# A change to a kernel

A Trainium2 kernel in Tile. Each change is traced through the code before it is run; then its result is given, and at the end why.

## The inputs

From the reference program:

~~~python
D_MODEL = 1024
BATCH = 1
SEQ = 2048
DEPTH = 1
CHUNK = 64
MEM_LEN = 256
FOX_HEADS = 8
FOX_HEAD_DIM = 64
FOX_WIDTH = FOX_HEADS * FOX_HEAD_DIM
POOL_WIDTH = D_MODEL - FOX_WIDTH
POOL_WINDOWS = (2, 4, 8, 16)
POOL_GROUPS = len(POOL_WINDOWS)
POOL_GROUP_DIM = POOL_WIDTH // POOL_GROUPS
IN_COLS = 3 * FOX_WIDTH + POOL_WIDTH + FOX_HEADS
MEM_HEADS = 4
MEM_HEAD_DIM = 128
MEM_WIDTH = MEM_HEADS * MEM_HEAD_DIM
D_FF = ((-(-8 * D_MODEL // 3) + 255) // 256) * 256
Q_BLOCK = 128
EPS = 1e-6
kernel_name = "fox_pool_hybrid_encoder"
_drawn_inputs = setup_inputs
def setup_inputs(seed: int = 0) -> dict:
    key = jax.random.key(seed)
    ks = jax.random.split(key, 24)
    f32 = jnp.float32
    D = D_MODEL
    def nrm(k, shape, fan_in):
        return jax.random.normal(k, shape, f32) * (fan_in ** -0.5)
    def gain(k, shape):
        return 1.0 + 0.05 * jax.random.normal(k, shape, f32)
    return {
        "x": jax.random.normal(ks[0], (BATCH, SEQ, D), f32),
        "mem": jax.random.normal(ks[1], (BATCH, MEM_LEN, D), f32),
        "g_mix": gain(ks[2], (DEPTH, D)),
        "w_in": nrm(ks[3], (DEPTH, D, IN_COLS), D),
        "b_forget": 3.0 + 0.5 * jax.random.normal(ks[4], (DEPTH, FOX_HEADS), f32),
        "g_q_fox": gain(ks[5], (DEPTH, FOX_HEAD_DIM)),
        "g_k_fox": gain(ks[6], (DEPTH, FOX_HEAD_DIM)),
        "w_pool": nrm(ks[7], (DEPTH, POOL_GROUPS, POOL_GROUP_DIM, POOL_GROUP_DIM), POOL_GROUP_DIM),
        "pool_scale": gain(ks[8], (DEPTH, POOL_WIDTH)),
        "w_out": nrm(ks[9], (DEPTH, D, D), D),
        "g_mem_q": gain(ks[10], (DEPTH, D)),
        "g_mem_kv": gain(ks[11], (DEPTH, D)),
        "w_mem_q": nrm(ks[12], (DEPTH, D, MEM_WIDTH), D),
        "w_mem_kv": nrm(ks[13], (DEPTH, D, 2 * MEM_WIDTH), D),
        "g_q_mem": gain(ks[14], (DEPTH, MEM_HEAD_DIM)),
        "g_k_mem": gain(ks[15], (DEPTH, MEM_HEAD_DIM)),
        "w_mem_out": nrm(ks[16], (DEPTH, MEM_WIDTH, D), MEM_WIDTH),
        "g_ffn": gain(ks[17], (DEPTH, D)),
        "w_gate_up": nrm(ks[18], (DEPTH, D, 2 * D_FF), D),
        "w_down": nrm(ks[19], (DEPTH, D_FF, D), D_FF),
    }
def setup_inputs(seed=0):
    import zlib
    import numpy as np
    out = dict(_drawn_inputs(seed))
    spreads = {}
    factors = {'g_q_fox': 6.075,
     'g_k_fox': 5.966,
     'g_mem_q': 8.0,
     'g_mem_kv': 8.0,
     'g_q_mem': 8.0,
     'g_k_mem': 8.0,
     'g_ffn': 8.0}
    for name, (base, spread) in spreads.items():
        noise = np.random.default_rng([zlib.crc32(name.encode()), seed]).standard_normal(out[name].shape)
        drawn = base * np.exp(spread * noise) if base else spread * noise
        out[name] = __import__('jax').numpy.asarray(drawn.astype(out[name].dtype))
    for name, factor in factors.items():
        out[name] = (out[name] * factor).astype(out[name].dtype)
    return out
~~~

## The kernel

This version passes the check below. Parts that the changes do not touch are left out, as marked.

~~~python
from contextlib import ExitStack
import concourse.bass as bass
import concourse.tile as tile
from concourse import mybir
from concourse.masks import make_identity
from concourse._compat import with_exitstack
F32 = mybir.dt.float32
F32R = mybir.dt.float32r
AF = mybir.ActivationFunctionType
ALU = mybir.AluOpType
AX = mybir.AxisListType
PSUM = bass.MemoryType.PSUM
DRAM = bass.MemoryType.DRAM
P = 128
S = 2048
D = 1024
KD = D // P
# ... lines 18 to 21 left out
POOLW = D - FOXW
NG = 4
MEM = 256
MH = 4
MW = MH * P
# ... lines 27 to 34 left out
def block_kernel(ctx: ExitStack, tc: tile.TileContext, x, xT, memT, cols, rows, w_qkvf, w_p, w_pool, w_out,
                 w_mem_q, w_mem_kv, w_mem_out, w_gu, w_down, g_ffn_row, out):
# ... lines 37 to 39 left out
    act, dve, pool, pe, sp = nc.scalar, nc.vector, nc.gpsimd, nc.tensor, nc.sync
    def opened(stack, name, bufs=1, **kw):
        return stack.enter_context(tc.tile_pool(name=name, bufs=bufs, reuse_waits="tile", **kw))
    def f(ap):
        return ap.bitcast(F32)
# ... lines 45 to 49 left out
    def sub_hi(lo, src, hi, eng=None):
        (eng or dve).tensor_tensor(out=lo, in0=src, in1=f(hi), op=ALU.subtract)
    def mm3(ps, st, mv, first, last, goes_on=False):
        (sh, sl), (mh, ml) = st, mv
# ... lines 54 to 58 left out
            pool.tensor_scalar(out=ms, in0=ms, scalar1=inv_n, scalar2=EPS, op0=ALU.mult, op1=ALU.add)
        else:
            pool.tensor_scalar(out=ms, in0=ms, scalar1=EPS, scalar2=None, op0=ALU.add)
        n = ms.shape[-1]
        pool.tensor_tensor(out=outp, in0=ms, in1=mhalf[:, :n], op=ALU.pow)
    cst = opened(ctx, "cst")
    dr = opened(ctx, "dr", space=DRAM)
    colt = cst.tile([P, 32], F32, name="colt")
    sp.dma_start(colt[:], cols)
    rowt = cst.tile([P, 200], F32, name="rowt")
    g_mix, g_mem_q, g_mem_kv = (colt[:, 8 * i:8 * i + 8] for i in range(3))
    pscale, gq_mem, gk_mem = colt[:, 24:28], colt[:, 28:29], colt[:, 29:30]
    gqf, gkf, bfor = rowt[:, 0:64], rowt[:, 64:128], rowt[:, 128:136]
    pinv = rowt[:, 136:200].rearrange("p (g t) -> p g t", g=NG)
    ident = cst.tile([P, P], F32, name="ident")
    make_identity(nc, ident[:])
    ones = cst.tile([P, P], F32, name="ones")
    pool.memset(ones[:], 1.0)
    gffn = cst.tile([P, KD], F32, name="gffn")
    mhalf = cst.tile([P, 16], F32, name="mhalf")
    pool.memset(mhalf[:], -0.5)
    gqs = rowt[:, :128].rearrange("p (a d) -> p a d", a=2)
    identr = cst.tile([P, P], F32R, name="identr")
    gqm = cst.tile([P, 1], F32, name="gqm")
    def more_constants():
        dve.tensor_copy(identr[:], ident[:])
        dve.tensor_scalar(out=gqf, in0=gqf, scalar1=-(DH ** -0.5), scalar2=None, op0=ALU.mult)
        dve.tensor_scalar(out=gqm[:], in0=gq_mem, scalar1=P ** -0.5, scalar2=None, op0=ALU.mult)
    rstd = cst.tile([P, NT], F32, name="rstd")
    qkT = [dr.tile([4, P, S], F32, name=f"qkT{n}") for n in range(2 * H // 4)]
    vd = dr.tile([H, P, NT, P], F32, name="vd")
    cd = dr.tile([P, P], F32, name="cd")
    ld = [dr.tile([P, 4], F32, name=f"ld{n}") for n in range(4 * H)]
    mkvd = dr.tile([4, P, 1024], F32, name="mkvd")
# ... lines 93 to 100 stand in the diff
    hpa = opened(hps, "hpa")
    def slab(n, pl=None, dt=F32):
        n = ("qs", "kh", "kl", "cb")[n]
        return (pl or hpa).tile([P, S], dt, tag=n, name=n, bufs=1)
    xstack, lstack = ExitStack(), ExitStack()
    zp = opened(lstack, "zp")
    fl = zp.tile([P, H, NT], F32, name="fl")
    xp = opened(xstack, "xp", side="right")
    class Slots:
        def __init__(self, pl, shape, name, n):
            self.pl, self.shape, self.name = pl, shape, name
            self.free = list(range(n))
        def take(self, dt):
            n = self.free.pop(0)
            return n, self.pl.tile(self.shape, dt, tag=f"{self.name}{n}", name=f"{self.name}{n}", bufs=1)
    xsl = Slots(xp, [P, 2, B], "xl", 9)
    xlow = []
    def x_load(b, src=xTk, qs=range(4)):
        while len(xlow) > 4:
            xsl.free.append(xlow.pop(0))
        tiles = []
        for q in qs:
            n, raw = xsl.take(F32)
            sp.dma_start(raw[:], src[:, 2 * q:2 * q + 2, b * B:(b + 1) * B])
            tiles.append((n, raw))
        return tiles
    def x_split(tiles, part=None, qs=range(4), join=True):
        for q in qs:
            n, raw = tiles[q]
            hi = xp.tile([P, 2, B], F32R, tag="xhi", name="xhi", bufs=8)
            act.copy(hi[:], raw[:])
            if part is not None:
                sq = xp.tile([P, 2, B], F32, tag="xsq", name="xsq", bufs=2)[:] if q else part
                act.activation(sq, raw[:], AF.Square, scale=1.0 / 32.0)
# ... lines 135 to 140 left out
            xsl.free.append(n)
            xlow.append(m)
            tiles[q] = hi, lo
    def x_part(tiles, k):
        return tuple(t_[:, k % 2] for t_ in tiles[k // 2])
    def x_parts(tiles):
        return tuple(zip(*(x_part(tiles, k) for k in range(KD))))
    def split_gain(hi, lo, raw, gain):
        act.activation(hi, raw, AF.Copy, scale=gain)
        dve.scalar_tensor_tensor(out=lo, in0=raw, scalar=gain, in1=f(hi), op0=ALU.mult, op1=ALU.subtract)
    def split(hi, lo, raw, gain=None, eng=None):
        if gain is None:
            act.copy(hi, raw)
            sub_hi(lo, raw, hi, eng)
        else:
            split_gain(hi, lo, raw, gain)
    whi = [None] * KD
    wlo = [None] * KD
    wph = [None] * KD
    wpl = [None] * KD
    HIS = 16
    with ExitStack() as c0:
# ... lines 163 to 172 left out
        def token_rstd(ssp, outp):
            ms = xp.tile([P, 2], F32, tag="ms", name="ms", bufs=2)
# ... lines 175 to 180 left out
        kv = [[kvp.tile([P, MW], F32, name=f"kv{m}{a}") for a in range(2)] for m in range(2)]
        wk = [None] * KD
        wsl = Slots(wa, [P, WP], "wl", KD)
        w_raw = [None] * KD
        def w_in_hi(k, dt):
            return wa.tile([P, WP], dt, tag=f"wh{k}", name=f"wh{k}", bufs=1)
        def load_kv(k):
            wk[k] = w_in_hi(k, F32)[:, :2 * MW]
            sp.dma_start(wk[k], w_mem_kv[k * P:(k + 1) * P, :])
        def split_kv(k):
            t_ = slab(k % 3, dt=F32R)
            hi, lo = t_[:, :2 * MW], t_[:, 2 * MW:]
            w_ = MW if k == 0 else 2 * MW
            for c in range(0, 2 * MW, w_):
                split(hi[:, c:c + w_], lo[:, c:c + w_], wk[k][:, c:c + w_], g_mem_kv[:, k:k + 1])
            return hi, lo
        def load_w_in(k):
            n, raw = wsl.take(F32) if k < KD - 1 else (None, slab(3))
            w_raw[k] = n, raw[:, :QKVF]
            sp.dma_start(w_raw[k][1], w_qkvf[k * P:(k + 1) * P, :])
        def split_w_in(k):
# ... lines 202 to 204 left out
            split(whi[k], wlo[k], raw, g_mix[:, k:k + 1])
            wsl.free.append(n)
# ... lines 207 to 216 left out
        mpart = xp.tile([P, 2, B], F32, tag="part", name="part", bufs=1)
        mr = cst.tile([P, 2], F32, name="mr")
        for k in range(KD):
# ... lines 220 to 222 left out
            elif k < 4:
# ... lines 224 to 230 left out
            for m in range(2):
                ms_ = slice(m * P, (m + 1) * P)
                for a in range(2):
                    as_ = slice(a * MW, (a + 1) * MW)
                    mm3(kv[m][a][:], (mh[:, ms_], ml[:, ms_]), (wh[:, as_], wl[:, as_]), k == 0, k == KD - 1)
            if k < 4:
                load_kv(k + 4)
            if k == 1:
                sp.dma_start(rowt[:], rows.partition_broadcast(P))
                load_w_in(0)
            if k == 3:
                for c in range(1, KD):
# ... lines 243 to 247 left out
            if k == 5:
                part = xp.tile([P, 2, B], F32, tag="part", name="part", bufs=1)
                x_split(xt, part[:])
        split_w_in(1)
        sp.dma_start(gffn[:], g_ffn_row.rearrange("(k p) -> p k", p=P))
        mks_ = [slab(n, dt=F32R)[:].rearrange("p (a c) -> p a c", a=2) for n in (2, 0)]
        mkv = [t_[:, a] for t_ in mks_ for a in range(2)]
        mkh, mkl = (t_.rearrange("p (h m) -> p h m", h=MH) for t_ in mkv[:2])
        mvh, mvl = (t_.rearrange("p (m c) -> p m c", m=2) for t_ in mkv[2:])
        mks, msk = ([zp.tile([P, MH, P], F32, tag="st", name="mks", bufs=4) for _ in range(2)] for _ in range(2))
# ... lines 258 to 260 left out
        for n in range(2, 4):
            sp.dma_start(mkvd[n], f(mkv[n]))
        kvs.close()
        def mem_key_norms():
            for m in range(2):
                act.activation(msk[m][:], mks[m][:], AF.Square)
                ms = zp.tile([P, MH], F32, tag="mkms", name="mkms", bufs=2)
                dve.tensor_reduce(out=ms[:], in_=msk[m][:], axis=AX.X, op=ALU.add)
                rk = zp.tile([P, MH], F32, tag="mkr", name="mkr", bufs=2)
# ... lines 270 to 272 left out
        def mem_keys():
# ... lines 274 to 279 left out
            for n in range(2):
                sp.dma_start(mkvd[n], f(mkv[n]))
        with ExitStack() as c1:
            zpp = opened(xstack, "zpp", space=PSUM)
            def project(i, j, hs, ls, ns, k_outer=False):
                zps = {n: zpp.tile([P, ZC[n + 1] - ZC[n]], F32, tag="z", name="zps", bufs=4) for n in ns}
                ts = slice(j * P, (j + 1) * P)
                for k, n in ([(k, n) for k in range(KD) for n in ns] if k_outer else [(k, n) for n in ns for k in range(KD)]):
                    sl = slice(ZC[n], ZC[n + 1])
                    mm3(zps[n][:], (hs[k][:, ts], ls[k][:, ts]), (whi[k][:, sl], wlo[k][:, sl]), k == 0, k == KD - 1)
# ... lines 290 to 296 left out
            for k in range(2, KD):
# ... lines 298 to 301 left out
            def normed_heads(i, z):
# ... lines 303 to 307 left out
                sp.dma_start(vd[:, :, i, :].rearrange("h p c -> p h c"), vq[:, :1024].rearrange("p (h c) -> p h c", h=H))
# ... lines 309 to 312 left out
                ms = zp.tile([P, 2 * H], F32, tag="zms", name="zms", bufs=2)
                dve.tensor_reduce(out=ms[:], in_=qf, axis=AX.X, op=ALU.add)
                rq = zp.tile([P, 2 * H], F32, tag="zrq", name="zrq", bufs=2)
# ... lines 316 to 330 left out
            def split_heads(*st):
                gained_heads(*st)
                return head_parts(*st)
            def to_heads(i, zr, qs):
                for q in qs:
                    st = zp.tile([P, 4, P], F32, tag="st", name="st", bufs=4)
# ... lines 337 to 340 left out
                    act.copy(st[:], tp[:])
                    sp.dma_start(qkT[q][:, :, i * P:(i + 1) * P].rearrange("h p t -> p h t"), st[:])
            wp = opened(lstack, "wp")
            def project_p(hs, ls, zs, ks, gs=range(NG)):
                per = NG // len(zs)
                for k, g in ([(k, g) for k in ks for g in gs] if per == 1 else
                             [(k, g) for g in gs for k in ks]):
                    mm3(zs[g // per][:, g % per], (wph[k][:, g * P:(g + 1) * P], wpl[k][:, g * P:(g + 1) * P]),
                        (hs[k], ls[k]), k == 0, k == KD - 1)
            def put_w_p(pl, k):
                wph[k] = pl.tile([P, POOLW], F32R, name=f"wph{k}")
                wpl[k] = pl.tile([P, POOLW], F32R, name=f"wpl{k}")
            def load_w_p(k):
                if k < NPRE:
                    raw = zp.tile([P, 4, P], F32, tag="st", name="wpr", bufs=4)
                else:
                    raw = xp.tile([P, 2, B], F32, tag="xsq" if k == NPRE else "part", name="wpr",
                                  bufs=2 if k == NPRE else 1)
                w_raw[k] = raw[:].rearrange("p a c -> p (a c)")
                sp.dma_start(w_raw[k], w_p[k * P:(k + 1) * P, :])
            def split_w_p(k):
                split(wph[k][:], wpl[k][:], w_raw[k], g_mix[:, k:k + 1])
            def stat_diag(b):
                diag = xp.tile([P, 2, B], F32, tag="xsq", name="diag", bufs=2)[:, 0].rearrange("p (j t) -> p j t", j=2)
# ... lines 365 to 372 left out
            def stat_rows(rbp):
                rb = xp.tile([P, 2, B], F32, tag="xsq", name="rbs", bufs=2)[:, 0]
                act.copy(rb, rbp[:])
                return rb
            def columns(b, zs, rb, prev):
                pT = pt.tile([P, NG, HIS + B], F32, tag="pT", name="pT", bufs=2)
# ... lines 379 to 382 left out
                per = NG // len(zs)
                for i, z in enumerate(zs):
# ... lines 385 to 387 left out
            def cumulated():
                HN = H * NT
                cp = lambda n: pt.tile([P, HN], F32, name=n)
                utri, e, mn = cp("utri"), cp("fe"), cp("fmin")
                pool.affine_select(out=utri[:], in_=ones[:], pattern=[[1, P]], compare_op=ALU.is_ge, fill=0.0, base=0,
                                   channel_multiplier=-1)
                flv = fl[:].rearrange("p h i -> p (h i)")
                dve.tensor_scalar(out=mn[:], in0=flv, scalar1=0.0, scalar2=None, op0=ALU.min)
                dve.scalar_tensor_tensor(out=e[:], in0=mn[:], scalar=2.0, in1=flv, op0=ALU.mult, op1=ALU.subtract)
                act.activation(e[:], e[:], AF.Exp)
                act.activation(e[:], e[:], AF.Ln, bias=ones[:, 0:1], scale=1.0)
                dve.tensor_tensor(out=e[:], in0=mn[:], in1=e[:], op=ALU.subtract)
                yield
                tots = pt.tile([P, H, NT], F32, name="tots")
                car = pt.tile([P, H, NT], F32, name="car")
                tot = tpp.tile([P, HN], F32, tag="ss", name="tot", bufs=1)
                pe.matmul(tot[:], lhsT=ones[:], rhs=e[:], start=True, stop=True)
                dve.tensor_copy(tots[:].rearrange("p h i -> p (h i)"), tot[:])
                pool.memset(car[:], 0.0)
                for i in range(1, NT):
                    dve.tensor_tensor(out=car[:, :, i:i + 1], in0=car[:, :, i - 1:i], in1=tots[:, :, i - 1:i], op=ALU.add)
                yield
                loc = tpp.tile([P, HN], F32, tag="ss", name="loc", bufs=1)
                pe.matmul(loc[:], lhsT=utri[:], rhs=e[:], start=True, stop=True)
                dve.tensor_tensor(out=e[:], in0=loc[:], in1=car[:].rearrange("p h i -> p (h i)"), op=ALU.add)
                yield
                ctp = tpp.tile([P, P], F32, tag="ss", name="ctp", bufs=1)
                pe.transpose(ctp[:], e[:], ident[:])
                dve.tensor_copy(mn[:], ctp[:])
                sp.dma_start(cd[:], mn[:])
                yield
            NPRE = 6
            NB = S // B
            zr, st_ = None, None
            for b in range(NB):
                hs, ls = x_parts(xt)
                for j in range(2):
# ... lines 425 to 433 stand in the diff
                    if i == 0:
                        zps = zps0
                    else:
                        zps = project(i, j, hs, ls, range(1))
                        if i > 1:
                            to_heads(i - 2, zr, (3,))
                        else:
                            mem_keys()
                        if j == 0:
                            ssp = token_sums(part)
                        zps.update(project(i, j, hs, ls, range(1, 4)))
                        zr = split_heads(*st_)
# ... lines 446 to 455 stand in the diff
                        to_heads(i - 1, zr, range(3))
                    st_ = normed_heads(i, z)
                    if j == 0:
                        if b + 1 < NB:
                            part = xp.tile([P, 2, B], F32, tag="part", name="part", bufs=1)
                            x_split(xt, part[:])
                        else:
# ... lines 463 to 468 stand in the diff
            project_p(*nxt, zs, range(NPRE))
            was.close()
            wp2 = opened(xstack, "wp2", side="right")
            wq_ = opened(xstack, "wo_pool", side="right")
            pt = opened(xstack, "pt", side="right")
            xt = x_load(1)
            for k in range(NPRE, KD):
                put_w_p(wp2, k)
                split_w_p(k)
            cum = cumulated()
            next(cum)
            gained_heads(*st_)
            raw_pool = zp.tile([P, NG, P], F32, tag="st", name="wr", bufs=4)
            sp.dma_start(raw_pool[:], w_pool.rearrange("g c d -> c g d"))
            x_split(xt, qs=range(2))
            wop_raw = []
            for g in range(NG):
                wop_raw.append(pt.tile([P, D], F32, tag="xr", name="wr", bufs=4))
                sp.dma_start(wop_raw[g][:], w_out[FOXW + g * P:FOXW + (g + 1) * P, :])
            project_p(*nxt, zs, range(NPRE, KD))
            pT = columns(0, zs, rb, None)
            x_split(xt, qs=range(2, 4))
            zr = head_parts(*st_)
            first.__exit__(None, None, None)
    cdr = cd[:].rearrange("(h i) t -> h (i t)", h=H)
    def load_values(h):
        v = hp.tile([P, NT, P], F32R, tag="v", name="v", bufs=2)
        sp.dma_start(f(v[:]), vd[h])
        return v
    def load_head(h, pl, queue=sp):
        qs, kh, kl = (slab(n, pl, F32R) for n in range(3))
        cb = slab(3, pl)
        queue.dma_start(f(qs[:]), qkT[h // 4][h % 4])
        for a in range(2):
# ... lines 503 to 506 left out
    with xstack:
        def split_part(pl, raw, name):
            hi = pl.tile([P, 512], F32R, name=name + "h")
            lo = pl.tile([P, 512], F32R, name=name + "l")
            split(hi[:], lo[:], raw)
            return hi, lo
        wpT = [wp2.tile([P, NG, P], F32R, name=f"wpT{c}") for c in "hl"]
        def turn_w_pool():
            tp = tpp.tile([P, NG, P], F32, tag="tp", name="tp", bufs=3)
            for g in range(NG):
                pe.transpose(tp[:, g], raw_pool[:, g], ident[:])
            for g in range(NG):
                split_gain(wpT[0][:, g], wpT[1][:, g], tp[:, g], pscale[:, g:g + 1])
        def fold_w_pool():
            for a in range(2):
                for g in range(NG):
# ... lines 523 to 525 left out
                    split(hi[:], lo[:], ps[:])
        def windows(b, pT):
            cur = pT
            mixed = pt.tile([P, NG, B], F32, tag="mixed", name="mixed")
            for st in range(NG):
                sh = 1 << st
                lead = 2 * sh - 1
                nx = pt.tile([P, NG, HIS + B], F32, tag=f"s{st % 2}", name=f"s{st}")
                dve.tensor_tensor(out=nx[:, st:, lead:], in0=cur[:, st:, lead:],
                                   in1=cur[:, st:, lead - sh:HIS + B - sh], op=ALU.add)
                dve.scalar_tensor_tensor(out=mixed[:, st], in0=nx[:, st, HIS:], scalar=1.0 / (2 * sh),
                                         in1=pT[:, st, HIS:], op0=ALU.mult, op1=ALU.subtract)
                if b == 0:
                    dve.tensor_tensor(out=mixed[:, st, :HIS], in0=nx[:, st, HIS:2 * HIS], in1=pinv[:, st],
                                      op=ALU.mult)
                    dve.tensor_tensor(out=mixed[:, st, :HIS], in0=mixed[:, st, :HIS], in1=pT[:, st, HIS:2 * HIS],
# ... lines 542 to 544 left out
        def mixed_parts(mixed):
            mxh = pt.tile([P, NG, B], F32R, tag="mxh", name="mxh", bufs=2)
            mxl = pt.tile([P, NG, B], F32R, tag="mxl", name="mxl", bufs=2)
# ... lines 548 to 550 left out
        def out_pool(b, mxh, mxl):
            for j in range(2):
                i = 2 * b + j
                ts = slice(j * P, (j + 1) * P)
                if b < NB - 1:
                    xr = pt.tile([P, D], F32, tag="xr", name="xr", bufs=4)[:]
                    sp.dma_start(xr, x[i * P:(i + 1) * P, :])
                else:
                    xr = x_last[:, j]
                for a in range(2):
                    ps = tpp.tile([P, 512], F32, tag="tp", name="oo", bufs=3)
                    for g in range(NG):
                        mm3(ps[:], (mxh[:, g, ts], mxl[:, g, ts]), (wop[g, a][0][:], wop[g, a][1][:]),
                            g == 0, g == NG - 1)
                    as_ = slice(a * 512, (a + 1) * 512)
                    dve.tensor_tensor(out=xr[:, as_], in0=ps[:], in1=xr[:, as_], op=ALU.add)
                (pool if b < NB - 1 else sp).dma_start(h1d[i][:], xr)
        with in_order():
            mixed, mxs, wop = {}, {}, {}
            for n in range(NB + 2):
                if 0 < n < NB:
                    hs, ls = nxt
                    zs = [zpp.tile([P, 2, B], F32, tag="z", name="zp", bufs=4) for _ in range(2)]
                    project_p(hs, ls, zs, range(KD), range(2))
# ... lines 575 to 579 left out
                    project_p(hs, ls, zs, range(KD), range(2, 4))
                    if n + 1 < NB:
                        xt = x_load(n + 1)
                        x_split(xt)
                    pT = columns(n, zs, rb, pT)
                    if n + 1 < NB:
                        rb = stat_rows(rbp)
                    if n <= 3:
                        next(cum)
                if n + 1 < NB:
                    nxt = x_parts(xt)
                if n == 5:
                    head0 = load_head(0, hpa)
                if n == NB:
                    lstack.close()
                    hp = opened(hps, "hp")
                    x_last = hp.tile([P, 2, D], F32, tag="v", name="xr", bufs=2)
                    sp.dma_start(x_last[:], x[(NT - 2) * P:, :].rearrange("(j p) c -> p j c", p=P))
                    v0 = load_values(0)
                if n == 2:
                    fold_w_pool()
                if n - 2 >= 0:
                    out_pool(n - 2, *mxs.pop(n - 2))
                if 0 <= n - 1 < NB:
                    mxs[n - 1] = mixed_parts(mixed.pop(n - 1))
                if n == 0:
                    rb = stat_rows(stat_bcast(stat_diag(1)))
                if n + 2 < NB:
                    diag = stat_diag(n + 2)
                if n < NB:
                    mixed[n] = windows(n, pT)
                if n == 1:
                    for a in range(2):
                        for g in range(NG):
                            wop[g, a] = split_part(wq_, wop_raw[g][:, a * 512:(a + 1) * 512], f"wop{g}{a}")
    LEAD, LAG = 22, 3
# ... lines 616 to 622 stand in the diff
        c = (wdp.tile([P, NT, P], F32R, tag="wd", name="v", bufs=1) if i == 1 else
             hp.tile([P, NT, P], F32R, tag="v", name="v", bufs=2))
        cats[i] = c[:, :NG], c[:, NG:2 * NG], f(c[:, 2 * NG:3 * NG])
        sp.dma_start(cats[i][2], catT[i // 4][:, i % 4 * P:(i % 4 + 1) * P].rearrange("(k p) t -> p k t", p=P))
    def split_cat(i):
        hi, lo, raw = cats[i]
        dve.tensor_copy(hi, raw)
        sub_hi(lo, raw, hi)
    with ExitStack() as c0:
        spool = opened(c0, "spool")
        tpool = opened(c0, "tpool")
        sps = opened(c0, "sps", space=PSUM)
        tps = opened(c0, "tps", space=PSUM)
        aps = opened(c0, "aps", space=PSUM)
        due = []
        def later(n, fn):
            due.append([n, fn])
        def tick():
            for e_ in due:
                e_[0] -= 1
            for e_ in [e_ for e_ in due if e_[0] <= 0]:
                due.remove(e_)
                e_[1]()
        def row_tile(b, g, dt):
            n, w_ = f"s{b}g{g}", min(1024, 512 * (b + 1) - 1024 * g)
            t_ = spool.tile([P, 4 * w_ + 2], dt, tag=n, name=n, bufs=1)
            if dt == F32R:
                dve.memset(f(t_[:, 4 * w_:]), 0.0)
            return t_[:, :4 * w_].rearrange("p (q c) -> p q c", q=4)
        def score_items(unit):
            h, b = unit["u"]
            qs, kh, kl, cb, v = unit["head"]
            unit["l"] = l = tpool.tile([P, 4, 2], F32, tag="l", name="l", bufs=4)
            pool.memset(l[:], 0.0)
            unit["exps"] = [[], []]
            tiles = [row_tile(b, g, F32) for g in range(b // 2 + 1)]
            for q in range(4):
                i = 4 * b + q
                n = (i + 1) * P
                s = [t_[:, q] for t_ in tiles]
# ... lines 663 to 667 left out
                for c in range(b + 1):
# ... lines 669 to 672 left out
                    for a, kk in enumerate((kh, kl)):
# ... lines 674 to 677 left out
                    if c == b:
                        ng = mx[:, 4:5] if b else mx[:, 0:1]
                        if b:
                            later(3, lambda mx=mx, ng=ng: dve.tensor_reduce(out=ng, in_=mx[:, :b + 1], axis=AX.X,
                                                                             op=ALU.min))
                        def expo(s=s, l=l, q=q, ng=ng, n=n, g=0):
                            v_ = s[g][:, :min(1024, n - 1024 * g)]
                            unit["exps"][g].append(act.activation(v_, v_, AF.Exp, bias=ng, scale=-1.0,
                                                                  accum_out=l[:, q, g:g + 1]))
                        later(EX, expo)
                        if n > 1024:
                            later(EX + X2, lambda expo=expo: expo(g=1))
                    yield True
            later(EX + X2 + INV, lambda: inverse(unit))
        def inverse(unit):
# ... lines 693 to 696 left out
            def turned_over():
                dve.reciprocal(li[:], li[:])
                sp.dma_start(ld[4 * h + b], li[:])
                later(BACK - RECIP, lambda: inverse_back(unit))
            later(RECIP, turned_over)
        def inverse_back(unit):
            h, b = unit["u"]
            unit["lb"] = lbs = tpool.tile([P, 512], F32, tag="lbs", name="lbs", bufs=3)
            sp.dma_start(lbs[:], ld[4 * h + b].rearrange("t q -> (t q)").partition_broadcast(P))
        def finish(unit, acc):
# ... lines 707 to 713 left out
            later(SCALE, lambda: scale(unit, fo))
        def scale(unit, fo):
# ... lines 716 to 720 left out
            (sp if h < H - 1 else pool).dma_start(cat, fo[:DH])
            if h < H - 1:
                later(ADDED, lambda: pool.dma_start(cat, fo[DH:], accum_op=ALU.add))
        nchunk = [0]
        def value_items(unit):
# ... lines 726 to 742 left out
            for j in range(nk):
# ... lines 744 to 748 left out
                qa = min(q0, 2)
                tp = tps.tile([P, 512], F32, tag="tp", name="tp", bufs=3)
                for q in range(q0, 4):
                    t_ = turned(tp[:, q * P:(q + 1) * P], rows[:, q, j % 8 * P:(j % 8 + 1) * P])
                    if j % 8 == 0:
                        needs(t_, exps[q])
                ph = tpool.tile([P, 512], F32R, tag="ph", name="ph", bufs=5)
                pl = tpool.tile([P, 512], F32R, tag="pl", name="pl", bufs=5)
                if qa < q0:
                    for t_ in (ph, pl):
                        pool.memset(f(t_[:, qa * P:q0 * P]), 0.0)
                sl = slice(q0 * P, 512)
                nchunk[0] += 1
                lag = LAG
                if nchunk[0] % SHARE == 0 and 0 < j < nk - 4 and not (h == H - 1 and b >= 2):
                    lag += 2
                    pf = tpool.tile([P, 512], F32, tag="pf", name="pf", bufs=2)
                    act.copy(pf[:], tp[:])
                    pool.tensor_tensor(out=ph[:], in0=pf[:], in1=ones[:, 0:1].to_broadcast([P, 512]), op=ALU.mult)
                    sub_hi(pl[:], pf[:], ph[:], pool)
                else:
                    act.copy(ph[:, sl], tp[:, sl])
                    sub_hi(pl[:, sl], tp[:, sl], ph[:, sl])
                wait.append([lag, (j, qa, ph, pl)])
                step()
                yield True
            def drain():
                step(True)
                finish(unit, acc)
            later(2, drain)
        heads = {0: (*head0, v0)}
        units = [dict(u=(h, b)) for h in range(H) for b in range(NT // 4)]
        def halves(pl):
            t_ = [slab(n, pl, F32R) for n in range(4)]
            return [(t_[n // 4][:, n % 4 * 512:(n % 4 + 1) * 512], t_[2 + n // 4][:, n % 4 * 512:(n % 4 + 1) * 512])
# ... lines 784 to 802 stand in the diff
                if b == 1 and h + 1 < H:
                    heads[h + 1] = load_head(h + 1, (hpa, hpb)[(h + 1) % 2])
                elif b == 1:
                    load_w_of()
                if b == 3 and h + 1 < H:
                    heads[h + 1] += (load_values(h + 1),)
                un["head"] = heads[h]
                yield from score_items(un)
            load_cat(0)
            later(4, lambda: split_cat(0))
            load_w_q()
        def all_values():
            for un in units:
                yield from value_items(un)
        with in_order(EN.DVE, EN.Activation):
            sg, vg = all_scores(), all_values()
            lead, more = 0, True
            while True:
                if more and lead < LEAD:
                    n = next(sg, None)
                    more = n is not None
                    lead += more
                else:
                    n = next(vg, None)
                    if n is None:
                        break
                    lead -= 1
# ... lines 830 to 837 stand in the diff
        return v_[:, :w]
    def turn(bank, src, n, hi, lo, gain=None, after=None):
        for q in range(0, n, 4):
            tp = bank()
            for e_ in range(4):
                if after is None:
                    pe.transpose(tp[:, e_], src[:, q + e_], ident[:])
                else:
                    needs(turned(tp[:, e_], src[:, q + e_]), after)
            if gain is None:
                act.copy(hi(q), tp[:])
                sub_hi(lo(q), tp[:], hi(q))
            else:
                act.activation(hi(q), tp[:], AF.Copy, scale=gain)
                dve.scalar_tensor_tensor(out=lo(q), in0=tp[:], scalar=gain, in1=f(hi(q)), op0=ALU.mult,
                                         op1=ALU.subtract)
    FT = 512
    hTd = [dr.tile([KD, P, FT], F32, name=f"hTd{n}") for n in range(S // FT)]
    actd = [[dr.tile([P, FT], F32, name=f"act{t}b{n}") for n in range(S // FT)] for t in range(NF)]
    SLABS = ("x11", "x12", "s2", "s1")
    NK = NF // 2
    wsum = [{f"t{n}": dr.tile([P, FT], F32, name=f"wt{n}k{k}") for n in range(1, 5)} for k in range(NK)]
    act_sum = [[{f"s{n}": dr.tile([P, FT], F32, name=f"as{n}k{k}p{p_}") for n in range(1, 5)} for k in range(NK)]
               for p_ in range(2)]
    late_d = {op: [dr.tile([P, FT], F32, name=f"{op}d{j}") for j in range(4)] for op in ("s3", "s4")}
    ops = {}
    def slab_op(op):
        n = SLABS.index(op)
        hi, lo = (slab(2 * (n % 2) + c, (hpa, hpb)[n // 2], F32R) for c in range(2))
        ops[op] = [(hi[:, j * FT:(j + 1) * FT], lo[:, j * FT:(j + 1) * FT]) for j in range(4)]
    def token_ops(ps_, j, raw, names, eng=dve):
        x11, x12, x21, x22 = raw
        for n, x_ in enumerate(raw):
            sp.dma_start(x_, hTd[2 * ps_ + n // 2][j + 4 * (n % 2)])
        tt = lambda o, p_, q_, op, e_=dve: e_.tensor_tensor(out=o, in0=p_, in1=q_, op=op)
        def put(nm, v):
            if nm in names:
                split(*ops[nm][j], v)
            elif nm in late_d:
# ... lines 877 to 881 left out
        tt(x21, x11, x21, ALU.subtract, eng)
# ... lines 883 to 887 left out
        tt(x12, x12, x11, ALU.subtract, eng)
# ... lines 889 to 891 left out
    def turn_normed(i, q, hn, tp, st, after=None):
# ... lines 893 to 898 left out
        dve.tensor_tensor(out=st[:], in0=tp[:], in1=gffn[:, q:q + 4].unsqueeze(2).to_broadcast([P, 4, P]), op=ALU.mult)
        pool.dma_start(hTd[i // 4][q:q + 4, :, i % 4 * P:(i % 4 + 1) * P].rearrange("k p t -> p k t"), st[:])
# ... lines 901 to 904 left out
    def word_pair():
        if not places:
            places.extend(range(8))
        t_ = pair_place(places.pop(0))
        return t_[:, 0], t_[:, 1]
    def weights_raw(t, pl, tag):
        raw = pl.tile([P, KD, 2, P], F32, tag=tag, name="graw", bufs=2 if tag == "v" else 1)
        sp.dma_start(raw[:], w_gu[t].rearrange("p (k a c) -> p k a c", k=KD, a=2))
        return raw
    def weight_ops(raw):
# ... lines 915 to 918 left out
        def put(nm, v):
            w[nm] = hi, lo = word_pair()
            split(quad(hi), quad(lo), v)
# ... lines 922 to 941 left out
    with ExitStack() as c0:
# ... lines 943 to 947 left out
        def h1t(i):
            h1 = h1p.tile([P, D], F32, tag="h1", name="h1", bufs=6)
            sp.dma_start(h1[:], h1d[i][:])
# ... lines 951 to 958 left out
        def out_fox(i, a):
            h1, (hi, lo, _) = h1s[i], cats[i]
            ps = bigp.tile([P, 512], F32, tag="mm", name="mmps", bufs=2)
            for g in range(NG):
                mm3(ps[:], (hi[:, g], lo[:, g]), wof[g, a], g == 0, g == NG - 1)
            as_ = slice(a * 512, (a + 1) * 512)
            dve.tensor_tensor(out=h1[:, as_], in0=ps[:], in1=h1[:, as_], op=ALU.add)
        def transposed(src, n, hi, lo, gain=None, tag="tp", after=None):
            turn(lambda: bigp.tile([P, 4, P], F32, tag=tag, name="tp2", bufs=2), src, n, hi, lo, gain, after)
        def query(h1):
            hT = wdp.tile([P, 2, KD, P], F32R, tag="wd", name="hT", bufs=1)
# ... lines 970 to 974 left out
            transposed(h1[:].rearrange("p (k d) -> p k d", k=KD), KD, lambda q: hTh[:, q:q + 4],
                       lambda q: hTl[:, q:q + 4])
            return r, hTh, hTl
        def query_norm(r, hTh, hTl):
            ps = bigp.tile([P, 512], F32, tag="mm", name="mmps", bufs=2)
            for k in range(KD):
                mm3(ps[:], (hTh[:, k], hTl[:, k]), wq[k], k == 0, k == KD - 1)
            mqt = ptp.tile([P, MW + 16], F32, tag="mq", name="mq", bufs=1)
            mq = mqt[:, :MW].rearrange("p (h d) -> p h d", h=MH)
            act.activation(mqt[:, :MW], ps[:], AF.Copy, scale=r[:])
# ... lines 985 to 991 left out
            return viewed(ptp, "mq", MW, pool).rearrange("p (h d) -> p h d", h=MH), done
# ... lines 993 to 997 left out
        def softmax(i, mqh, mql, late):
# ... lines 999 to 1003 left out
            pmt = ptp.tile([P, D + 16], F32, tag=f"pm{i % 2}", name="pm", bufs=1)
            pm = pmt[:, :D].rearrange("p (h m) -> p h m", h=MH)
# ... lines 1006 to 1009 left out
            eng = dve if late else pool
            done = eng.tensor_tensor(out=pm, in0=pm, in1=l4[:].unsqueeze(2).to_broadcast([P, MH, MEM]), op=ALU.mult)
            return viewed(ptp, f"pm{i % 2}", D, eng), done
# ... lines 1013 to 1030 left out
        def mem_out(i, h1, mo, a):
# ... lines 1032 to 1038 left out
            if a == 1:
# ... lines 1040 to 1043 left out
                hn = (h1p.tile([P, D], F32, tag="h1", name="hn", bufs=6) if last else
                      ptp.tile([P, D + 16], F32, tag=f"pm{i % 2}", name="hn", bufs=1))[:, :D]
# ... lines 1046 to 1050 left out
                hns[i] = (hn, None) if last else (viewed(ptp, f"pm{i % 2}", D, pool), done)
        hns = {}
        def ffn_turn(i):
            hn, after = hns.pop(i)
            own = h1p.tile([P, KD, P], F32, tag="h1", name="hst", bufs=6) if i == NT - 5 else None
            for q in range(0, KD, 4):
# ... lines 1057 to 1063 left out
        tokens = lambda n: [next(todo, None) for _ in range(n)]
        with in_order(EN.SP):
# ... lines 1066 to 1074 left out
            for job in last_parts:
                job()
            mkv = [pair_place(n)[:].rearrange("p a c -> p (a c)") for n in range(4)]
            mkh, mkl = (t_.rearrange("p (h m) -> p h m", h=MH) for t_ in mkv[:2])
            mvh, mvl = (t_.rearrange("p (m c) -> p m c", m=2) for t_ in mkv[2:])
            wm = {}
            for n in range(NT + 1):
# ... lines 1082 to 1092 left out
                if n < 2:
                    for e_ in range(2 * n, 2 * n + 2):
                        sp.dma_start(f(mkv[e_]), mkvd[e_])
                elif n < 4:
                    for h in range(2 * n - 4, 2 * n - 2):
                        for a in range(2):
                            wm[h, a] = hi, lo = [w4.tile([P, 512], F32R, name=f"wm{h}{a}{c}") for c in "hl"]
                            raw = hp.tile([P, 512], F32, tag="cm", name="wmr", bufs=3)
                            sp.dma_start(raw[:], w_mem_out[h * P:(h + 1) * P, a * 512:(a + 1) * 512])
                            split(hi[:], lo[:], raw[:])
# ... lines 1103 to 1125 left out
                elif i < NT:
# ... lines 1127 to 1131 left out
                elif i < NT:
# ... lines 1133 to 1150 left out
    with hps, ExitStack() as c0:
        fb = opened(c0, "ffb")
        fps = opened(c0, "fps", space=PSUM)
        last_pair.append(fb)
# ... lines 1155 to 1157 left out
        def late_ops():
            for op in ("s4", "s3", "x22"):
                ops[op] = [tuple(fb.tile([P, FT], F32R, tag=f"{op}{c}{j}", name=f"{op}{c}{j}", bufs=1)[:]
                                 for c in "hl") for j in range(4)]
        def load_late(op):
            late_raw[op] = [temp("xr") for _ in range(4)]
            for j in range(4):
                sp.dma_start(late_raw[op][j], hTd[1][j + 4] if op == "x22" else late_d[op][j][:])
        def put_late(op):
            for j in range(4):
                split(*ops[op][j], late_raw[op][j])
        late_raw = {}
        def late_tile(i):
            halves = [temp("h2") for _ in range(2)]
            ms = fb.tile([P, 2], F32, tag="fms", name="fms", bufs=2)
            for a, hv in enumerate(halves):
                sp.dma_start(hv, h2d[i][:, a * FT:(a + 1) * FT])
# ... lines 1175 to 1196 left out
        def load_down(k):
            down_raw[k] = raw = wdp.tile([P, 4, FT], F32, tag="wd", name="wdr", bufs=1)
            for c in range(2):
                sp.dma_start(raw[:, 2 * c:2 * c + 2],
# ... lines 1201 to 1213 left out
        def gate_up(ps_, between, follow, head, turned=0):
            prev = None
            blocks = {}
            for t in range(NF + 1):
                cur = None
                if t < NF:
                    for job in between.get((t, 0), ()):
                        job()
                    w = head if t == 0 and head else weight_ops(weights_raw(t, hp, "v"))
                    for job in between.get((t, 1), ()):
                        job()
# ... lines 1225 to 1229 left out
                    for job in between.get((t, 2), ()):
                        job()
# ... lines 1232 to 1257 left out
                if cur:
# ... lines 1259 to 1261 left out
                    for job in between.get((t, 3), ()):
                        job()
# ... lines 1264 to 1269 left out
        def down(ps_, between):
# ... lines 1271 to 1281 left out
            for n, (xs, wsrc, banks, begins, to) in enumerate(products):
# ... lines 1283 to 1291 left out
                def residual(j):
                    o = temp("o")
                    rows_, cs = place(j)
                    sp.dma_start(o, h2d[rows_.start // P][:, cs])
# ... lines 1296 to 1304 left out
                for k in range(NK):
                    for job in between.get(step, ()):
                        job()
# ... lines 1308 to 1311 left out
                    sp.dma_start(raw[:, m], xs(k))
                    sp.dma_start(raw[:, m + 1], wsrc(k))
                    split(*x, raw[:, m])
                    split(*w, raw[:, m + 1])
# ... lines 1316 to 1331 left out
        with in_order(EN.SP):
# ... lines 1333 to 1336 left out
            early = {(0, 2): [lambda: put_late("s3")], (0, 3): [lambda: put_late("x22")], (1, 1): [lambda: put_late("s4")]}
            for n in range(LATE):
                early[4 + 2 * n, 1] = [lambda n=n: turns.update({n: late_tile(NT - LATE + n)})]
                for a in range(2):
                    early.setdefault((5 + 2 * n + a, 1 - a), []).append(lambda n=n, a=a: turns[n](a))
            for k in range(NK):
                early.setdefault((2 * k, 1), []).append(lambda k=k: load_down(k))
                early.setdefault((2 * k + 1, 1), []).append(lambda k=k: down_sums(k))
            def next_ops(j):
# ... lines 1346 to 1350 left out
                for _ in token_ops(1, j, [raw[:, n] for n in range(4)], OPS):
                    pass
            for ps_ in range(2):
                ops_now = dict(ops)
                after = down(ps_, {20 + 14 * j: [lambda j=j: next_ops(j)] for j in range(4)} if ps_ == 0 else {})
                gate_up(ps_, early if ps_ == 0 else {}, after, head if ps_ == 0 else None, ps_)
                for _ in after:
                    pass
def _laid_out(inp):
# ... lines 1360 to 1362 left out
    pinv = np.zeros((NG, 16), np.float32)
    for g in range(NG):
# ... lines 1365 to 1367 left out
    gu = a["w_gate_up"][0].reshape(KD, P, 2, NF, P)
    wd = a["w_down"][0]
    cols = [col(a["g_mix"][0], 8), col(a["g_mem_q"][0], 8), col(a["g_mem_kv"][0], 8),
            col(a["pool_scale"][0], 4), col(a["g_q_mem"][0], 1), col(a["g_k_mem"][0], 1), np.zeros((P, 2), np.float32)]
    rows = [a["g_q_fox"][0], a["g_k_fox"][0], a["b_forget"][0], pinv.reshape(-1)]
    arr = {
# ... lines 1374 to 1377 left out
        "w_pool": a["w_pool"][0], "w_out": a["w_out"][0], "w_mem_q": a["w_mem_q"][0],
        "w_mem_kv": a["w_mem_kv"][0], "w_mem_out": a["w_mem_out"][0],
        "w_gu": gu.transpose(3, 1, 0, 2, 4).reshape(NF, P, KD * 2 * P),
# ... lines 1381 to 1384 left out
def kernel(**inputs):
# ... lines 1386 to 1389 left out
    for name, a in _laid_out(inputs).items():
        arrays[f"in_{name}_dram"] = a
        args.append(nc.dram_tensor(f"in_{name}_dram", a.shape, mybir.dt.from_np(a.dtype), kind="ExternalInput").ap())
    args.append(nc.dram_tensor("out_0_dram", (S, D), F32, kind="ExternalOutput").ap())
# ... lines 1394 to 1396 left out
    return r.results[0]["out_0_dram"].reshape(1, S, D)
~~~

## The check

Each version is built for the chip and then run in the instruction-level simulator with its race detector on. The run must end, and the outputs must be finite and agree with the reference within bounds. A version can fail by a data race, a semaphore race, a deadlock, NaN or inf, wrong values, a read of memory that it has not written, or a refusal by the build. The simulator fills memory that was never written with NaN and refuses most reads of bytes that still belong to an earlier tile. Tile gives a tile its slot at its first write; tiles of one tag take their slots in the order in which the code first writes them, while other ready work may be reordered; a deadlock over slots is found when the kernel is built.

## Change 1, to the kernel above

~~~diff
--- before.py
+++ after.py
@@ -93,8 +93,8 @@
     catT = [dr.tile([FOXW, 512], F32, name=f"catT{n}") for n in range(4)]
     h1d = [dr.tile([P, D], F32, name=f"h1d{n}") for n in range(NT)]
     h2d = [dr.tile([P, D], F32, name=f"h2d{n}") for n in range(NT)]
-    wod = [dr.tile([P, D], F32, name=f"wod{n}") for n in range(NG)]
-    wqd = [dr.tile([2 * P, MW], F32, name=f"wqd{n}") for n in range(KD // 2)]
+    wpd = [dr.tile([2, P, 512], F32, name=f"wpd{n}") for n in range(14)]
+    wqd = dr.tile([2 * P, MW], F32, name="wqd")
     xTk = xT.rearrange("(k p) t -> p k t", p=P)
     B = 256
     hps = ExitStack()
@@ -425,9 +425,14 @@
                     i = 2 * b + j
                     if j == 0:
                         xt = x_load((b + 1) % NB)
-                    elif b < NPRE:
-                        put_w_p(wp, b)
-                        load_w_p(b)
+                    elif b < 7:
+                        early = [xp.tile([P, 512], F32, tag="xsq", name="early", bufs=2)[:] for _ in range(2)]
+                        for n, raw in zip(range(2 * b, 2 * b + 2), early):
+                            sp.dma_start(raw, w_out[n // 2 * P:(n // 2 + 1) * P, n % 2 * 512:(n % 2 + 1) * 512] if n < 8 else
+                                         w_mem_q[(n - 8) * P:(n - 7) * P, :])
+                        if b < NPRE:
+                            put_w_p(wp, b)
+                            load_w_p(b)
                     elif b == NB - 1:
                         for k in range(NPRE, KD):
                             load_w_p(k)
@@ -446,10 +451,8 @@
                         if j == 0:
                             token_rstd(ssp, rstd[:, i:i + 2])
                     z = scaled(i, zps)
-                    if 2 <= i < 6:
-                        sp.dma_start(wod[i - 2][:], w_out[(i - 2) * P:(i - 1) * P, :])
-                    elif 6 <= i < 10:
-                        sp.dma_start(wqd[i - 6][:], w_mem_q[2 * (i - 6) * P:2 * (i - 5) * P, :])
+                    if i == 14:
+                        sp.dma_start(wqd[:], w_mem_q[6 * P:, :])
                     if i == NT - 3:
                         rb = stat_rows(stat_bcast(stat_diag(0)))
                     if i > 0:
@@ -463,6 +466,12 @@
                             x_split(xt)
                     elif b < NPRE:
                         split_w_p(b)
+                    if j == 1 and b < 7:
+                        for n, raw in zip(range(2 * b, 2 * b + 2), early):
+                            hi, lo = (zp.tile([P, 512], F32R, tag="st", name=f"early{c}", bufs=4) for c in "hl")
+                            split(hi[:], lo[:], raw, None if n < 8 else g_mem_q[:, n - 8:n - 7])
+                            for c, t_ in enumerate((hi, lo)):
+                                sp.dma_start(wpd[n][c], f(t_[:]))
             nxt = x_parts(xt)
             zs = [zpp.tile([P, 2, B], F32, tag="z", name="zp", bufs=4) for _ in range(NG)]
             to_heads(NT - 2, zr, (3,))
@@ -616,7 +625,7 @@
     EX, X2, INV = 7, 2, 2
     BACK, SCALE, ADDED = 22, 12, 8
     SHARE, RECIP = 8, 4
-    rest, last_parts = [], []
+    last_parts = []
     hpb = opened(hps, "hpb")
     wof, wq, cats = {}, {}, {}
     def load_cat(i):
@@ -784,19 +793,18 @@
                         for n in range(8)]
         def load_w_of():
             for n, (hi, lo) in enumerate(halves(hpa)):
-                g, a = n // 2, n % 2
-                wof[g, a] = hi, lo
-                sp.dma_start(f(lo), wod[g][:, a * 512:(a + 1) * 512])
-                later(10 + 4 * n, lambda hi=hi, lo=lo: split(hi, lo, f(lo), eng=pool))
+                wof[n // 2, n % 2] = hi, lo
+                for c, t_ in enumerate((hi, lo)):
+                    sp.dma_start(f(t_), wpd[n][c])
         def load_w_q():
             for n, (hi, lo) in enumerate(halves(hpb)):
                 wq[n] = hi, lo
-                sp.dma_start(f(lo), wqd[n // 2][n % 2 * P:(n % 2 + 1) * P, :])
-                job = lambda hi=hi, lo=lo, n=n: split(hi, lo, f(lo), g_mem_q[:, n:n + 1])
-                if n < 4:
-                    later(8 + 3 * n, job)
+                if n < 6:
+                    for c, t_ in enumerate((hi, lo)):
+                        sp.dma_start(f(t_), wpd[8 + n][c])
                 else:
-                    (rest if n < 6 else last_parts).append(job)
+                    sp.dma_start(f(lo), wqd[(n - 6) * P:(n - 5) * P, :])
+                    last_parts.append(lambda hi=hi, lo=lo, n=n: split(hi, lo, f(lo), g_mem_q[:, n:n + 1]))
         def all_scores():
             for un in units:
                 h, b = un["u"]
@@ -830,8 +838,6 @@
                 tick()
             while due:
                 tick()
-            for job in rest:
-                job()
     def viewed(pl, tag, w, eng):
         v_ = pl.tile([P, w + 16], F32R, tag=tag, name=tag, bufs=1)
         eng.memset(f(v_[:, w:]), 0.0)
~~~

### Trace

1. Hunks in order.
 - DRAM: `wod` (4 tiles) and `wqd` (a list of 4) become `wpd`, 14 tiles of [2, P, 512], and one `wqd` of [2P, MW].
 - Projection loop, j == 1, b < 7: two `early` tiles, pool `xp`, tag "xsq", bufs=2, are loaded by `sp` from `w_out` or `w_mem_q`.
 - The copies to `wod`/`wqd` at i 2..9 go; one copy to `wqd` is made at i == 14.
 - End of a j == 1 trip: the `early` tiles are split into `zp` tiles of tag "st" (bufs=4) and stored to `wpd`.
 - `rest` goes, with its loop; `load_w_of` and `load_w_q` read `wpd`; only n = 6, 7 keep a split in `last_parts`.

2. Are the indices of `wpd` consistent? Writer: b=0 gives n=0,1, b=3 gives 6,7, b=4 gives 8,9, b=6 gives 12,13, so 14 tiles. For n=5, `w_out[n // 2 * P...` reads rows 256..383 and columns 512..1023. The reader sets `wof[n // 2, n % 2]`, so `wof[2, 1]`, the same block. For n=13, w_mem_q rows 640..767 with gain column 5; the reader takes `wpd[8 + n]` with n=5. Index c=0 is hi and c=1 is lo on both sides. These agree.

3. Is `wqd` written before it is read, and in bounds? `sp.dma_start(wqd[:], w_mem_q[6 * P:, :])` copies rows 768..1023, 256 rows, into [256, 512]. The readers take `wqd[(n-6) * P:(n-5) * P]`, rows 0..127 and 128..255. DRAM tiles from pool `dr` carry dependencies like the others. Closed.

4. Operand kinds. `split(hi[:], lo[:], raw, ...)` gives `act.copy` or `act.activation` with a [P,1] scale, then a VectorE subtract; all operands are SBUF and 512 columns wide, and `raw` is already an AP. The DMA moves F32 to F32 through `f(...)`, so there is no cast, which the Trainium skill's DMA page reserves for SWDGE. `load_head` fills F32R slabs with the same bitcast. The bytes stored are those the engines wrote as F32R. Legal.

5. Tag "st" at the end of a trip. For b < 6, `load_w_p(b)` takes one "st" slot at the start of j == 1 and `split_w_p(b)` releases it before the early splits. `to_heads(i - 1, zr, range(3))` takes three more, each freed by its store. Then come hi, lo for n even and hi, lo for n odd: four tiles, each freed by its own `sp.dma_start(wpd[n][c], ...)`. Nothing written later is needed to free them. With b=6 no `load_w_p` runs at all. This tag has no loop of waits.

6. Tag "xsq", first trip. At b=0, j=0, `x_split(xt, part[:])` uses three "xsq" tiles in turn, for q=1,2,3, each released by its readers (the summing lines are left out, lines 135 to 140). At j=1 `early[0]` and `early[1]` take both slots. Their last reads are the two splits at the end of the same j == 1 trip. Between load and split, for i=1, the printed calls are `project`, `mem_keys`, `split_heads`, `scaled`, `to_heads`, `normed_heads`, `split_w_p`. `token_sums` and `x_split` belong to j == 0. The printed code takes no third "xsq" tile here.

7. Middle trip, b=3, j=1, i=7: same pattern, `to_heads(5, zr, (3,))` included. Both slots are free before the `x_split` at b=4, j=0. Fine.

8. Last trip, b=6, j=1: i = 13. `elif b < 7` holds, so `early` for n=12, 13 is loaded into both "xsq" slots. NT is 16 (S/P), so `if i == NT - 3` is also true at i=13: `rb = stat_rows(stat_bcast(stat_diag(0)))`. `stat_diag` allocates `xp.tile([P, 2, B], F32, tag="xsq", name="diag", bufs=2)`, and `stat_rows` allocates "rbs" of the same tag. Both are first written after the `early` tiles and before the splits that read them. So diag needs the slot of an early tile, and that slot is freed only by a split issued further down the trip. The tag has two slots and four tiles overlap in program order. Before the change, diag and rbs had both slots to themselves.

9. Can the splits be moved ahead of diag to free the slots? Their inputs are the loaded weights and an "st" slot, neither of which depends on diag in the printed lines. With free reordering the build could schedule the splits first. The question becomes whether this loop is held in order. The end of the block has `first.__exit__(None, None, None)`. No printed line enters `first`, and the loop and everything after it up to that exit is printed, so it was entered before the loop, in a left-out line. Elsewhere the manual scopes are stacks closed by `close()`, and the next phase opens `with in_order():`. So `first` is most plausibly an `in_order` scope, though its engines are not printed.

10. Under an in-order ScalarE the cycle is closed. `act.copy(rb, rbp[:])` in `stat_rows` stands before the `act.activation` of the early split with gain (n=12). The copy needs rbp, which needs diag, which needs a slot that only opens after that activation (and the VectorE subtract) has read `early`. The copy itself also needs the second slot, held by n=13. ScalarE thus waits for its own later instruction. An in-order VectorE alone would close it too if diag is written there, but the writing engine is left out (lines 365 to 372). If `first` orders SP only, the printed instructions form no cycle.

11. Remaining places. At b=7, j=1 `load_w_p(6)` uses "xsq" with rb held and diag done: one slot is free. In `load_w_of` the DMAs into hpa slabs replace `later` jobs; Tile orders them behind the last readers of those slabs. In `load_w_q`, n=4, 5 no longer need `rest`, and their values come from `wpd` complete. `last_parts` still covers n=6, 7 and runs before `query_norm`. No fault here.

12. Weighing. Indices, gains and DRAM order hold. The one conflict is at i=13, where diag and rbs ask for the two "xsq" slots while both early tiles wait for splits written later. If the loop is in order, as the `first` scope suggests, this is a cycle over slots found when the kernel is built; only a freer schedule escapes it. The forecast is a deadlock.

Verdict before the run: it deadlocks (chance of passing: 14 in 100).

### Result

The version deadlocked.

~~~text
DeadlockException: Deadlock detected!
Tile diag_3038 (needed by I-3039, InstTensorScalarPtr from kernel.py::366) is waiting for a slot of tag 'xsq' of pool 'xp' (bufs=2); all of that tag's slots are held by early_2916, early_2917.
If the tiles on a line above must be live at the same time, raise bufs= for their tag or give some of them another tag.
  line 1400, in kernel: with tile.TileContext(nc) as tc:
~~~

## Trying a fix

Step 8 found it: `diag_3038` waits at line 366, in I-3039, for an "xsq" slot, while both are held by `early_2916` and `early_2917`, the tiles for n=12 and 13. Their splits must precede `stat_diag(0)` and `stat_rows` at i=13.

~~~diff
--- before.py
+++ after.py
@@ -454,6 +454,4 @@
                     if i == 14:
                         sp.dma_start(wqd[:], w_mem_q[6 * P:, :])
-                    if i == NT - 3:
-                        rb = stat_rows(stat_bcast(stat_diag(0)))
                     if i > 0:
                         to_heads(i - 1, zr, range(3))
@@ -473,4 +471,6 @@
                             for c, t_ in enumerate((hi, lo)):
                                 sp.dma_start(wpd[n][c], f(t_[:]))
+                    if i == NT - 3:
+                        rb = stat_rows(stat_bcast(stat_diag(0)))
             nxt = x_parts(xt)
             zs = [zpp.tile([P, 2, B], F32, tag="z", name="zp", bufs=4) for _ in range(NG)]
~~~

Both early tiles are now split before diag and rbs are written, so each of these finds a slot that earlier instructions free. `rb` is first needed in `columns(0, ...)`, after the loop; at i=15 `load_w_p(6)` can take diag's slot. The risk is the left-out body of `stat_bcast`, whose PSUM tile now comes after `to_heads` and `normed_heads`, or a later fault in the new `wpd` loads that the deadlock hid. Both seem small. Chance of passing: 83 in 100.

The patched version passed the check.

The pass confirms that the clash lay in the order at i=13 and that no later fault stood behind it. The patch cures the fault; it was not run on a chip. "must precede" is too strong: a tag of its own for `early`, if SBUF has room for it, would also separate the tiles. All the early loads and stores stay; what changes is that `stat_diag(0)` and `stat_rows` now stand behind the work from `to_heads` to the splits.

## Why change 1 failed

The rule comes from the text of the check and the message: a tile takes its slot at its first write, and tiles of one tag are first written in code order. When every slot of a tag is held, the last use of one of the holders (here a read) must therefore be able to run before the first write of the next tile of that tag. Before the change, the "xsq" tiles of `x_split` had their readers in the j == 0 part, ahead of `stat_diag(0)`.

On a chip. The build stops while the instructions are being ordered, so no program exists and nothing reaches a chip.

The trace in hindsight. The forecast of a deadlock was right, and step 8 decided it. Two details in steps 8 and 10 go too far. Step 8 says "four tiles overlap in program order"; `diag` is passed only to `stat_bcast`, which precedes the `rbs` copy, so likely at most three need to be live together. Step 10 says the copy "needs the second slot, held by n=13"; once one slot opened, `diag` and then `rbs` could use it in turn. The cycle stands without either. The list of calls in step 6 leaves out `put_w_p` and `load_w_p`, which follow the early loads; at b=0 they take no "xsq" tile, so its conclusion holds. Steps 9 and 10 rested on the left-out entry of `first` and the unprinted engine of `diag`. The deadlock settles that the splits did not go ahead, though not what order held them back. The pass of the patched version bears out step 11, which found no fault in the remaining places.

To carry over. When a change holds new tiles of an existing tag over a stretch of code, here from the top of a loop trip to its end, list every other tile of that tag written in between, including those under a condition true in one trip only, such as `if i == NT - 3`. Compare the live count with bufs there. Where it is larger, ask whether a last use that frees a slot can run before the waiting tile's first write; if none can, the build deadlocks.
